# A change to a kernel

A Trainium2 kernel in raw Bass. Each change is traced through the code before it is run; then its result is given, and at the end why.

## The inputs

From the reference program:

~~~python
D_MODEL = 1024
BATCH = 1
SEQ = 1024
DEPTH = 1
DEC_BATCH = 8
DEC_SEQ = 8
PAST_LEN = 2048
PAGE_SIZE = 128
HEAD_DIM = 64
N_HEADS = 8
N_KV_HEADS = 2
ATTN_WIDTH = N_HEADS * HEAD_DIM
KV_WIDTH = N_KV_HEADS * HEAD_DIM
ROPE_DIM = HEAD_DIM // 4
ROPE_THETA = 500000.0
IDX_HEADS = 8
IDX_DIM = 64
TOPK_MAX = 256
QBLK = 128
POOL_WIDTH = D_MODEL - ATTN_WIDTH
POOL_WINDOWS = (2, 4, 8, 16)
POOL_GROUP = POOL_WIDTH // len(POOL_WINDOWS)
POOL_STATE = max(POOL_WINDOWS) - 1
MIX_WIDTH = POOL_WIDTH + ATTN_WIDTH
IN_SPLITS = (POOL_WIDTH, ATTN_WIDTH, KV_WIDTH, KV_WIDTH, IDX_HEADS * IDX_DIM, IDX_DIM, IDX_HEADS)
IN_WIDTH = POOL_WIDTH + ATTN_WIDTH + 2 * KV_WIDTH + IDX_HEADS * IDX_DIM + IDX_DIM + IDX_HEADS
N_GROUPS = 4
EXPERTS_PER_GROUP = 8
N_EXPERTS = N_GROUPS * EXPERTS_PER_GROUP
EXPERT_TOPK = 2
EXPERT_HIDDEN = 256
MOE_BLOCK = 128
NORM_EPS = 1e-6
kernel_name = 'hybrid_pool_dsa_hmoe_step'
_drawn_inputs = setup_inputs
def setup_inputs(seed: int = 0) -> dict:
    key = jax.random.key(seed)
    ks = jax.random.split(key, 24)
    n_pages = PAST_LEN // PAGE_SIZE
    n_pool = (DEC_BATCH * n_pages * 5) // 4
    f32 = jnp.float32
    nrm = lambda k, shape, s: jax.random.normal(k, shape, f32) * s
    page_table = jax.random.permutation(ks[6], n_pool)[:DEC_BATCH * n_pages].reshape(DEC_BATCH, n_pages).astype(jnp.int32)
    return {
        'x_prompt': nrm(ks[0], (BATCH, SEQ, D_MODEL), 1.0),
        'x_sample': nrm(ks[1], (DEC_BATCH, DEC_SEQ, D_MODEL), 1.0),
        'cache_k': nrm(ks[2], (DEPTH, n_pool, PAGE_SIZE, N_KV_HEADS, HEAD_DIM), 1.0),
        'cache_v': nrm(ks[3], (DEPTH, n_pool, PAGE_SIZE, N_KV_HEADS, HEAD_DIM), 1.0),
        'cache_idx_k': nrm(ks[4], (DEPTH, n_pool, PAGE_SIZE, IDX_DIM), 1.0),
        'state_pool': nrm(ks[5], (DEPTH, DEC_BATCH, POOL_STATE, POOL_WIDTH), 1.0),
        'page_table': page_table,
        'norm_mix_g': 1.0 + nrm(ks[7], (DEPTH, D_MODEL), 0.05),
        'w_in': nrm(ks[8], (DEPTH, D_MODEL, IN_WIDTH), D_MODEL ** -0.5),
        'pool_w': nrm(ks[9], (DEPTH, len(POOL_WINDOWS), POOL_GROUP, POOL_GROUP), POOL_GROUP ** -0.5),
        'pool_scale': 1.0 + nrm(ks[10], (DEPTH, POOL_WIDTH), 0.1),
        'w_out': nrm(ks[11], (DEPTH, MIX_WIDTH, D_MODEL), MIX_WIDTH ** -0.5),
        'norm_ffn_g': 1.0 + nrm(ks[12], (DEPTH, D_MODEL), 0.05),
        'router_group_w': nrm(ks[13], (DEPTH, D_MODEL, N_GROUPS), D_MODEL ** -0.5),
        'router_group_b': nrm(ks[14], (DEPTH, N_GROUPS), 0.01),
        'router_expert_w': nrm(ks[15], (DEPTH, D_MODEL, N_EXPERTS), D_MODEL ** -0.5),
        'router_expert_b': nrm(ks[16], (DEPTH, N_EXPERTS), 0.01),
        'expert_w_gate': nrm(ks[17], (DEPTH, N_EXPERTS, D_MODEL, EXPERT_HIDDEN), D_MODEL ** -0.5),
        'expert_w_up': nrm(ks[18], (DEPTH, N_EXPERTS, D_MODEL, EXPERT_HIDDEN), D_MODEL ** -0.5),
        'expert_w_down': nrm(ks[19], (DEPTH, N_EXPERTS, EXPERT_HIDDEN, D_MODEL), EXPERT_HIDDEN ** -0.5),
        'final_norm_g': 1.0 + nrm(ks[20], (D_MODEL,), 0.05),
    }
def setup_inputs(seed=0):
    import zlib
    import numpy as np
    out = dict(_drawn_inputs(seed))
    spreads = {}
    factors = {'router_group_b': 3.865, 'router_expert_b': 3.827}
    for name, (base, spread) in spreads.items():
        noise = np.random.default_rng([zlib.crc32(name.encode()), seed]).standard_normal(out[name].shape)
        drawn = base * np.exp(spread * noise) if base else spread * noise
        out[name] = __import__('jax').numpy.asarray(drawn.astype(out[name].dtype))
    for name, factor in factors.items():
        out[name] = (out[name] * factor).astype(out[name].dtype)
    return out
~~~

## The kernel

This version passes the check below. Parts that the changes do not touch are left out, as marked.

~~~python
from contextlib import ExitStack
import numpy as np
import concourse.bass as bass
from concourse import mybir
F32 = mybir.dt.float32
BF16 = mybir.dt.bfloat16
U32 = mybir.dt.uint32
I32 = mybir.dt.int32
ALU = mybir.AluOpType
ACT = mybir.ActivationFunctionType
AX = mybir.AxisListType
P = 128
D = 1024
KC = D // P
SEQ = 1024
NT = SEQ // P
SB, ST = 8, 8
SR = SB * ST
NTOK = SEQ + SR
TILES = NT + 1
PAST, PAGE = 2048, 128
# ... lines 22 to 27 stand in the diff
TOPK = 256
NIN = 1864
CU, CQ, CK, CV, CQI, CKI, CWI = 0, 512, 1024, 1152, 1280, 1792, 1856
WINDOWS = (2, 4, 8, 16)
# ... lines 32 to 40 left out
SCALE = HD ** -0.5
# ... lines 42 to 51 left out
CC = {}
_at = 0
for _n, _w in (("ident", P), ("dmask", P), ("tri", P), ("ones", P), ("cos", TILES * ROPE), ("sin", TILES * ROPE),
               ("pinv", 4 * 16), ("iota", NE), ("tailmask", ST), ("diag", ST), ("tokid", TILES), ("pmod", 1), ("eps", 1), ("z", 1)):
    CC[_n] = (_at, _at + _w)
    _at += _w
NCONST = _at
def constants():
    c = np.zeros((P, NCONST), np.float32)
    def put(name, a):
        lo, hi = CC[name]
        a = np.asarray(a, np.float32)
        c[:a.shape[0], lo:hi] = a.reshape(a.shape[0], -1)
    r = np.arange(P)
    put("ident", np.eye(P))
    put("dmask", np.where(r[None, :] <= r[:, None], 0.0, -BIG))
    put("tri", (r[:, None] < r[None, :]))
    put("ones", np.ones((P, P)))
    half = ROPE // 2
    inv = np.power(np.float32(500000.0), -np.arange(half, dtype=np.float32) / np.float32(half)).astype(np.float32)
    pos = np.zeros((TILES, P), np.float32)
    pos[:NT] = np.arange(SEQ).reshape(NT, P)
    pos[NT, :SR] = PAST + np.arange(SR) % ST
    ang = (pos[:, :, None] * inv).astype(np.float32)
    co, si = np.cos(ang), np.sin(ang)
    put("cos", np.concatenate([co, co], -1).transpose(1, 0, 2))
    put("sin", np.concatenate([-si, si], -1).transpose(1, 0, 2))
    put("pinv", np.tile(np.stack([1.0 / np.minimum(np.arange(16) + 1, w) for w in WINDOWS]).reshape(1, -1), (P, 1)))
# ... lines 80 to 86 stand in the diff
    put("eps", np.full((P, 1), EPS))
    s = np.zeros((SR, SB, NH, ST), np.float32)
    for b in range(SB):
        for t in range(ST):
            s[b * ST + t, b, :, t] = 1.0
# ... lines 92 to 94 left out
def program(nc, x_prompt, x_sample, cache_k, cache_v, cache_idx_k, state_pool, page_table, norm_mix_g, w_in,
# ... lines 96 to 100 left out
    with ctx:
        def sem(name):
            return ctx.enter_context(nc.semaphore(name))
        TOTAL = 53200
        mem = ctx.enter_context(nc.sbuf_tensor("mem", [P, TOTAL], F32))
        ps = ctx.enter_context(nc.psum_tensor("ps", [P, 8, 512], F32))
        at = [0]
        def cut(n, shape=None, dt=F32):
            lo = at[0]
            at[0] += n
            assert at[0] <= TOTAL, at[0]
            v = mem[:, lo:lo + n]
            if dt is not F32:
                v = v.bitcast(dt)
            if shape:
                names = "abcd"[:len(shape)]
                v = v.rearrange(f"p ({' '.join(names)}) -> p {' '.join(names)}", **dict(zip(names, shape)))
            return v
        con = cut(NCONST)
        selb = cut(SB * SR // 2, (SB, SR), BF16)
        stat = cut(256)
        gb = cut(D)
        psc = cut(4)
        early = at[0]
        kT = cut(NTOK)
        q_at = at[0]
        qT = cut(4 * NTOK, (4, NTOK))
        kiT = cut(NTOK)
        V = cut(TILES * P, (TILES, P))
        mix_at = at[0]
        mixP = cut(4 * NTOK, (4, NTOK))
        mask_at_word = at[0]
        mask = cut(36 * P // 2, None, BF16)
        kin = mask.bitcast(F32)[:, 3 * P // 2:3 * P // 2 + 2 * SLOTS * HD].rearrange("p (a s d) -> p a s d", a=2, s=SLOTS)
        SC = cut(33 * P)
        junk = cut(512, None, BF16)
        selG = cut(512, None, BF16)
        selT = cut(512, None, BF16)
# ... lines 139 to 148 stand in the diff
        qiT = cut(2 * 512, (2, 4, P))
        u2 = cut(2 * 4 * (P + HALO), (2, 4, P + HALO))
        uS = cut(4 * SB * (ST + HALO), (4, SB, ST + HALO))
        xb = cut(3 * D, (3, D))
        xnT = cut(2 * D, (2, KC, P))
        Z = cut(ZS * HD, (ZS, HD))
# ... lines 155 to 161 left out
        at[0] = persistent
# ... lines 163 to 165 left out
        SCs = cut(LS)
        sG = cut(LS // 2, None, BF16)
        sT = cut(LS // 2, None, BF16)
        sJ = cut(LS // 2, None, BF16)
# ... lines 170 to 177 stand in the diff
        hb = cut(2 * D, (2, D))
        x2 = cut(2 * D, (2, D))
        x2T = cut(D, (KC, P))
        Osb = cut(512)
        mixA = cut(512, (4, P))
        at[0] = region
        mixS = cut(4 * SR, (4, SR))
        Os = cut(P)
        KTs = cut(LS)
        Ps = cut(LS)
# ... lines 188 to 190 left out
        Vnew = rl[:, :, :].rearrange("p a n -> p (a n)")[0:ST, :].rearrange("t (b n) -> t b n", b=SB)
        assert at[0] <= TOTAL
        at[0] = early
        rows_at = TOTAL - 2 * OSLOTS * D
        wgu, wdn = [], []
        for start, end in ((q_at, mix_at), (mask_at_word, rl_end), (rows_at, rows_at + OSLOTS * D),
                           (rows_at + OSLOTS * D, rows_at + 2 * OSLOTS * D)):
            at[0] = start
            wgu.append(cut(2 * KC * HID, (2, KC, HID)))
            wdn.append(cut(2 * D, (2, D)))
            assert at[0] <= end
        at[0] = persistent + 1400
# ... lines 203 to 206 left out
        assert at[0] <= TOTAL
        hc = cut(TILES * D, (TILES, D))
        sq = cut(D // 2, None, BF16)
        assert at[0] <= rows_at
        at[0] = rows_at
        o1 = cut(OSLOTS * D, (OSLOTS, D))
        o2 = cut(OSLOTS * D, (OSLOTS, D))
        at[0] = mix_at
        ob = cut(2 * D, (2, D))
        assert at[0] <= mask_at_word
        def const(name, rows=P):
            lo, hi = CC[name]
            return con[0:rows, lo:hi]
        def ident(n):
            return con[0:n, CC["ident"][0]:CC["ident"][0] + n]
        def cs(name, i, rows):
            lo = CC[name][0] + i * ROPE
            return con[0:rows, lo:lo + ROPE]
        def rows(i):
            return SR if i == NT else P
        ssq, std, rstd = stat[:, 0:9], stat[:, 9:18], stat[:, 18:27]
        lo_, hi_, mid_, midh_ = (stat[:, 30 + 7 * j:37 + 7 * j] for j in range(4))
        cnt_, t1_, t2_, need_ = (stat[:, 219 + 7 * j:226 + 7 * j] for j in range(4))
# ... lines 230 to 236 stand in the diff
        ssq3, std3, rstd3 = stat[:, 192:201], stat[:, 201:210], stat[:, 210:219]
        rt_at = [0]
        def rcut(n, dt=F32):
# ... lines 240 to 259 left out
        cntE, ovE, ovS, ovX, ovT = (rcut(NE) for _ in range(5))
        OS, DB, DF = (rcut(2 * TILES) for _ in range(3))
# ... lines 262 to 268 left out
        assert rt_at[0] <= 1400
# ... lines 270 to 285 left out
        w_dram = nc.dram_tensor("index_weights", (SR, NH), F32, kind="Internal").ap()
# ... lines 287 to 296 left out
        PART = {"T0": 0, "T1": 1, "U": 2, "Q": 3, "QI": 4, "KV": 5, "S0": 6, "S1": 7}
        order = [("T0", "state"), ("T0", ("x", 0)), ("T1", ("x", 0))]
        score_steps = {}
        m = 0
        for n in range(TILES + 1):
            if n < TILES:
                order += [(q, n) for q in ("U", "Q", "KV", "QI")]
            if n + 1 < TILES:
                order += [("T0", ("x", n + 1)), ("T1", ("x", n + 1))]
            if n:
                order += [("T0", ("q", n - 1)), ("T1", ("qi", n - 1)), ("T0", ("k", n - 1)), ("T1", ("pool", n - 1))]
                if n - 1 in (0, TILES - 1):
                    order += [("T0", ("u", n - 1))]
                i = ORDER[n - 1]
                score_steps[n - 1] = []
                if 2 <= i < NT:
                    for lo in range(0, P * (i + 1), 512):
                        for h in range(NH):
                            score_steps[n - 1].append((m, lo, min(512, P * (i + 1) - lo), h))
# ... lines 316 to 327 stand in the diff
            return ([("OT", i)] if i < NT else []) + [
                ("OP", i, 0), ("OP", i, 1), ("SQ", i), ("NM", i), ("XR", i, 0), ("XR", i, 1), ("LG", i), ("RK", i)]
        def step(kind, idx):
            return [(kind,) + divmod(idx, NH)] if idx < NT * NH else []
        tasks = step("S", 0) + step("S", 1) + step("S", 2) + step("T", 0)
        for i in range(NT):
            for h in range(NH):
                tasks += step("S", i * NH + h + 3) + step("T", i * NH + h + 1)
# ... lines 336 to 375 left out
        for b in range(SB):
# ... lines 377 to 379 left out
            if b:
                tks("o", b - 1)
            if b + 2 < SB:
# ... lines 383 to 393 stand in the diff
            use[tag] = seen
        def claim(pe, tag, q, key):
            if use[tag, q, key]:
                pe.wait_ge(emptied[tag + q], use[tag, q, key])
        def settle(pe, tag):
            for q, n in use[tag].items():
                pe.wait_ge(emptied[tag + q], n)
        def take(eng, tag, q, key):
            eng.wait_ge(filled[tag + q], use[tag, q, key] + 1)
        def copied(eng, tag, q, key):
            eng.wait_ge(emptied[tag + q], use[tag, q, key] + 1)
# ... lines 405 to 410 left out
        init_done = sem("init_done")
# ... lines 412 to 415 left out
        state_out = sem("state_out")
        wscr_out, wsc_in, pt_in = sem("index_weights_out"), sem("index_weights_in"), sem("page_table_in")
        pidx_ready = sem("page_rows_ready")
# ... lines 419 to 424 stand in the diff
        xr_in, h_out, x2_out = ([sem(f"{n}{s}") for s in range(2)] for n in ("residual_in", "h_out", "x2_out"))
        ssq2_ready, std2_ready, x2_ready, A_ready, ASUM_ready = (
            sem("ssq2_ready"), sem("std2_ready"), sem("x2_ready"), sem("A_ready"), sem("ASUM_ready"))
# ... lines 428 to 467 left out
        def _(sp):
            sp.dma_start(con[:, :], const_table).then_inc(consts_in, 16)
# ... lines 470 to 480 left out
            sp.dma_start(psc[:, :], pool_scale[0].rearrange("(g c) -> c g", g=4),
                         allow_slow_non_contiguous=True).then_inc(small_in, 16)
            for c in range(SPP):
                sp.dma_start(pt_i[c:P:SPP, :], page_table.rearrange("b j -> j b"),
                             allow_slow_non_contiguous=True).then_inc(pt_in, 16)
            sp.dma_start(pool_sample[0, :, 0:HALO - ST, :], state_pool[0, :, ST:HALO, :]).then_inc(state_out, 16)
            for n in range(2, TILES):
                if n >= 3:
                    take(sp, "1", "T1", ("x", n - 3))
                rows_in(n)
                if n == 2:
# ... lines 492 to 500 stand in the diff
                src = w_out[0, 512 + 256 * g:512 + 256 * g + 256, :].rearrange("(h d) n -> d h n", d=HD)
                sp.dma_start(wout[HD * g:HD * g + HD, 4:8, :], src).then_inc(wout_in, 16)
            sp.dma_start(rw[:, :, 0:NG], router_group_w[0].rearrange("(c p) n -> p c n", p=P)).then_inc(rw_in, 16)
# ... lines 504 to 510 left out
            def tail(i):
                s, r = i % 2, rows(i)
                copied(sp, "2b", "M", ("OP", i, 1))
# ... lines 514 to 528 left out
            def weights(e, w):
                for half, src in ((0, gate_k), (1, up_k)):
                    sp.dma_start(wgu[w][:, half], dyn(src, e)).then_inc(we_in[w], 16)
# ... lines 532 to 534 left out
            copied(sp, "2c", "PV", SB - 1)
# ... lines 536 to 571 left out
        def _(pool):
            steps = [0]
            def link(ins):
                steps[0] += 1
# ... lines 576 to 582 stand in the diff
            pool.wait_ge(init_done, 4)
            pool.wait_ge(head_select_in, 16)
            link(pool.tensor_copy(selb[0:SR].rearrange("p b r -> p (b r)"), sumA[0:SR, 0:SB * SR]))
            pool.tensor_copy(mask[:, 0:P], const("dmask")).then_inc(init_done, 1)
            pool.tensor_copy(mask[:, 2 * P:3 * P], const("dmask")).then_inc(init_done, 1)
# ... lines 588 to 591 left out
            def rope(n):
                i = ORDER[n]
                r = rows(i)
                copied(pool, "1", "QI", n)
                z = Z[0:r, 0:19, :]
                c = cs("cos", i, r).unsqueeze(1).broadcast_to([r, 19, ROPE])
                s = cs("sin", i, r).unsqueeze(1).broadcast_to([r, 19, ROPE])
                hf = ROPE // 2
                link(pool.tensor_tensor(rt1[0:r], z[:, :, 0:ROPE], c, ALU.mult))
                link(pool.tensor_tensor(rt2[0:r, :, 0:hf], z[:, :, hf:ROPE], s[:, :, 0:hf], ALU.mult))
                link(pool.tensor_tensor(rt2[0:r, :, hf:ROPE], z[:, :, 0:hf], s[:, :, hf:ROPE], ALU.mult))
# ... lines 603 to 610 left out
            def pooling(n):
                i = ORDER[n]
                copied(pool, "1", "U", n)
                if i == NT:
                    T = ST + HALO
# ... lines 616 to 627 left out
                g4 = slice(0, 4)
                link(pool.tensor_tensor(cutv(sa, g4, 1, T), cutv(u, g4, 1, T), cutv(u, g4, 0, T - 1), ALU.add))
                g3 = slice(1, 4)
                link(pool.tensor_tensor(cutv(sb_, g3, 3, T), cutv(sa, g3, 3, T), cutv(sa, g3, 1, T - 2), ALU.add))
                g2 = slice(2, 4)
                link(pool.tensor_tensor(cutv(sa, g2, 7, T), cutv(sb_, g2, 7, T), cutv(sb_, g2, 3, T - 4), ALU.add))
                link(pool.tensor_tensor(cutv(sb_, 3, 15, T), cutv(sa, 3, 15, T), cutv(sa, 3, 7, T - 8), ALU.add))
                if n:
                    take(pool, "1", "T1", ("pool", n - 1))
                for g, w in enumerate(WINDOWS):
# ... lines 638 to 642 left out
                    else:
                        lo = CC["pinv"][0] + 16 * g
                        pool.tensor_tensor(d[:, g, 0:16], src[:, g, HALO:HALO + 16], con[:, lo:lo + 16], ALU.mult)
                        link(pool.tensor_scalar(d[:, g, 16:P], src[:, g, HALO + 16:T], 1.0 / w, None, ALU.mult))
# ... lines 647 to 653 stand in the diff
            norm_weight(1)
            for n in range(TILES):
                rope(n)
                pooling(n)
                if n + 2 < TILES:
                    norm_weight(n + 2)
                if n == 0:
                    pool.wait_ge(pt_in, 16 * SPP)
                    pool.tensor_scalar(pidx, pt_i, float(SPP), const("pmod")[:, 0:1], ALU.mult, ALU.add).then_inc(pidx_ready, 1)
                if n == 4:
# ... lines 664 to 678 stand in the diff
            link(pool.memset(zslots, 0))
            pool.dma_start(slot_dram[0:NBLK * CAP].rearrange("(p c) k -> p (c k)", p=P), zero).then_inc(slots_cleared, 16)
            per = OVB * CAP * D // (P * 512)
            pool.dma_start(eo_dram[NE * CAP:NBLK * CAP, :].rearrange("(p c) n -> p (c n)", p=P).rearrange("p (c n) -> p c n", c=per),
                           zslots.bitcast(F32)[:, 0:512].unsqueeze(1).broadcast_to([P, per, 512])).then_inc(slots_cleared, 16)
# ... lines 684 to 714 left out
            pool.dma_start(slot_tok[0:CAP, 0:NE].bitcast(I32), slot_dram[0:NE * CAP, 0:1].rearrange("(c p) k -> p (c k)", p=CAP),
                           allow_slow_non_contiguous=True).then_inc(slots_in, 16)
# ... lines 717 to 729 left out
            with pool.If(some > 0):
# ... lines 731 to 736 left out
                pool.dma_start(slot_tok[0:CAP, NE:NBLK].bitcast(I32),
                               slot_dram[NE * CAP:NBLK * CAP, 0:1].rearrange("(c p) k -> p (c k)", p=CAP),
                               allow_slow_non_contiguous=True).then_inc(ov_slots, 16)
# ... lines 740 to 759 left out
        def _(pe):
            mm = nc.tensor.matmul
            tr = nc.tensor.transpose
            def x_turn(n):
                r = rows(ORDER[n])
                pe.wait_ge(xn_ready, n + 1)
                for c in range(2):
# ... lines 767 to 769 left out
                    ins.then_inc(filled[f"1T{c}"], 1)
            def project(n):
# ... lines 772 to 783 left out
                ins.then_inc(filled["1U"], 1)
                for part, spans in (("Q", ((CQ, CK, 0),)), ("KV", ((CK, CQI, 0), (CKI, NIN, CQI - CK))), ("QI", ((CQI, CKI, 0),))):
# ... lines 786 to 790 left out
                    ins.then_inc(filled["1" + part], 1)
            def z_turn(n):
# ... lines 793 to 798 left out
                ins.then_inc(filled["1T0"], 1)
# ... lines 800 to 806 left out
                ins.then_inc(filled["1T1"], 1)
# ... lines 808 to 810 left out
                ins.then_inc(filled["1T0"], 1)
            def pool_out(n):
# ... lines 813 to 816 left out
                claim(pe, "1", "T1", ("pool", n))
                for g in range(4):
                    ins = mm(ps[:, 1, g * r:(g + 1) * r], pw[:, g, :], dT[:, g * r:(g + 1) * r], start=True, stop=True)
                ins.then_inc(filled["1T1"], 1)
            def u_turn(n):
                claim(pe, "1", "T0", ("u", n))
                for g in range(4):
                    if ORDER[n] == NT:
                        ins = tr(ps[0:SR, 0, g * P:(g + 1) * P], uC[:, g, :], ident(P))
                    else:
                        ins = tr(ps[0:HALO, 0, g * P:(g + 1) * P], u2[:, ORDER[n] % 2, g, P:P + HALO], ident(P))
                ins.then_inc(filled["1T0"], 1)
            def scores(n):
                i = ORDER[n]
                copied(pe, "1", "T1", ("qi", n))
                copied(pe, "1", "T0", ("k", n))
                for m, lo, w, h in score_steps[n]:
                    hf = HD * (h % 2)
                    claim(pe, "1", f"S{m % 2}", ("s", m))
                    mm(ps[:, 6 + m % 2, 0:w], qiT[hf:hf + HD, i % 2, h // 2, :], kiT[hf:hf + HD, lo:lo + w],
                       start=True, stop=True).then_inc(filled[f"1S{m % 2}"], 1)
            pe.wait_ge(consts_in, 32)
            pe.wait_ge(state_in, 16)
            claim(pe, "1", "T0", "state")
            for g in range(4):
                ins = tr(ps[:, 0, g * SB * HALO:(g + 1) * SB * HALO], stt_in[0:SB * HALO, g * P:(g + 1) * P], ident(SB * HALO))
            ins.then_inc(filled["1T0"], 1)
# ... lines 844 to 856 left out
            settle(pe, "1")
            pe.drain().then_inc(phase1, 1)
            pe.wait_ge(phase1, 4)
# ... lines 860 to 890 stand in the diff
                    pe.wait_ge(sec_done, SB)
                    pe.nop().then_inc(filled["2aACC"], 1)
            ki_turn(0)
# ... lines 894 to 903 left out
            def q_k(i, h):
                part = h % 2
                g, w = h // GH, P * (i + 1)
                claim(pe, "2b", f"A{part}", ("S", i, h))
                for lo in range(0, w, 512):
                    e = min(512, w - lo)
                    ins = mm(ps[:, 2 * part + lo // 512, 0:e], qT[HD * g:HD * (g + 1), h % GH, i * P:(i + 1) * P],
                             kT[HD * g:HD * (g + 1), lo:lo + e], start=True, stop=True)
                ins.then_inc(filled[f"2bA{part}"], 1)
            def p_turn(i, h):
                pe.wait_ge(s_exp, i * NH + h + 1)
                for c in range(0, i + 1, 4):
                    part = pt_use["T", i, h, c]
                    claim(pe, "2b", f"PT{part}", ("T", i, h, c))
                    for j in range(c, min(c + 4, i + 1)):
                        ins = tr(ps[:, 4 + part, (j - c) * P:(j - c + 1) * P], Sm[:, (i * NH + h) % 3, j * P:(j + 1) * P], ident(P))
                    ins.then_inc(filled[f"2bPT{part}"], 1)
            def p_v(i, h):
                if h == 0:
                    claim(pe, "2b", "O", ("V", i))
                g = h // GH
                for c in range(0, i + 1, 4):
                    copied(pe, "2b", f"PT{pt_use['T', i, h, c]}", ("T", i, h, c))
                for j in range(i + 1):
                    ins = mm(ps[:, 6, h * HD:(h + 1) * HD], PT[:, h % 2, j, :], V[:, j, g * HD:(g + 1) * HD],
                             start=(j == 0), stop=(j == i))
                ins.then_inc(av_done, 1)
                if h == NH - 1:
                    pe.wait_ge(av_done, (i + 1) * NH)
                    pe.nop().then_inc(filled["2bO"], 1)
            def tail(t):
# ... lines 935 to 944 left out
                elif kind == "OP":
# ... lines 946 to 950 left out
                    for k in range(8):
                        if k < 4:
                            lhs = mixP[:, k, tok]
                        else:
                            lhs = mixS[:, k - 4, :] if i == NT else mixA[:, k - 4, :]
# ... lines 956 to 971 left out
                ins.then_inc(filled["2bM"], 1)
# ... lines 973 to 981 left out
            for q in ("A0", "A1", "PT0", "PT1", "O"):
                pe.wait_ge(emptied["2b" + q], use["2b"][q])
            pe.wait_ge(emptied["2bM"], use["2b", "M", ("OP", NT, 0)])
# ... lines 985 to 988 left out
            def keys(b):
                s = b % 2
                pe.wait_ge(K_in[s], 16 * (b // 2 + 1))
                for c in range(4):
# ... lines 993 to 996 left out
                    ins.then_inc(filled[f"2cTK{part}"], 1)
            def scores_of(b):
                claim(pe, "2c", "SS", b)
                smv = smask[0:SR, 0:PAST].rearrange("r (p s) -> r s p", s=SLOTS)
                lhs = QB[:, b].rearrange("p g h t -> p (g h t)")
# ... lines 1002 to 1010 left out
                ins.then_inc(filled["2cSS"], 1)
            def probs_turn(b):
                copied(pe, "2c", "SS", b)
                for c in range(3):
# ... lines 1015 to 1022 left out
                    ins.then_inc(filled[f"2cTK{part}"], 1)
            def values(b):
# ... lines 1025 to 1030 left out
                mm(ps[0:SR, 7, 0:P], PTs[0:ST, SLOTS, :], Vnew[:, b, :], start=False, stop=True).then_inc(filled["2cPV"], 1)
            def out_turn(b):
# ... lines 1033 to 1035 left out
                tr(ps[:, 5 + part, 0:SR], Os[0:SR, :], ident(SR)).then_inc(filled[f"2cTK{part}"], 1)
# ... lines 1037 to 1054 left out
            mm(ps[:, 7, 0:NE], const("ones"), ASUM[:, :], start=True, stop=True).then_inc(filled["2bM"], 1)
# ... lines 1056 to 1128 left out
        def _(act):
            fn = nc.scalar.activation
            def copy(out, in_, scale=1.0):
                return fn(out, in_, ACT.Copy, scale=scale)
            def four(v, r):
                return v[:, 0:4 * r].rearrange("p (g t) -> p g t", g=4)
            def root(n):
                r = rows(ORDER[n])
                act.wait_ge(ssq_ready, n + 1)
                fn(std[0:r, n:n + 1], ssq[0:r, n:n + 1], ACT.Sqrt, scale=1.0 / D, bias=const("eps", r)).then_inc(std_ready, 1)
            def scale_rows(n):
                r = rows(ORDER[n])
                act.wait_ge(rstd_ready, n + 1)
                copy(xb[0:r, n % 3, :], xb[0:r, n % 3, :], scale=rstd[0:r, n:n + 1]).then_inc(xs_ready, 1)
            def keep_xT(n):
                r = rows(ORDER[n])
                for c in range(2):
                    take(act, "1", f"T{c}", ("x", n))
                    copy(xnT[:, n % 2, 4 * c:4 * c + 4, 0:r], ps[:, c, :].rearrange("p (g t) -> p g t", g=4)[:, :, 0:r])\
                        .then_inc(emptied[f"1T{c}"], 1)
            def keep_u(n):
                i = ORDER[n]
                r = rows(i)
                take(act, "1", "U", n)
                if n >= 2:
                    act.wait_ge(d_ready, n - 1)
                u = four(ps[:, PART["U"], :], r)
                if i == NT:
                    copy(uC, u)
                    copy(uS[:, :, :, HALO:HALO + ST], u.rearrange("p g (b t) -> p g b t", b=SB)).then_inc(emptied["1U"], 1)
                else:
                    if i:
                        act.wait_ge(emptied["1U"], n)
                        copy(u2[:, i % 2, :, 0:HALO], u2[:, (i - 1) % 2, :, P:P + HALO])
                    else:
                        act.wait_ge(init_done, 4)
                    copy(u2[:, i % 2, :, HALO:HALO + P], u).then_inc(emptied["1U"], 1)
            def keep_rows(n):
                i = ORDER[n]
                r = rows(i)
                if n:
                    act.wait_ge(kv_out, 48 * n)
                    take(act, "1", "T0", ("k", n - 1))
                take(act, "1", "Q", n)
                copy(Z[0:r, 0:8, :].rearrange("p (b g) d -> p g b d", g=NKV),
                     ps[0:r, PART["Q"], :].rearrange("p (g b d) -> p g b d", g=NKV, b=GH)).then_inc(emptied["1Q"], 1)
                take(act, "1", "KV", n)
                kv = ps[0:r, PART["KV"], :]
                copy(Z[0:r, 8:10, :].rearrange("p a d -> p (a d)"), kv[:, 0:P])
                copy(V[0:r, i, :], kv[:, P:2 * P])
                copy(Z[0:r, 18, :], kv[:, 2 * P:2 * P + HD])
                copy(W[0:r, i, :], kv[:, 2 * P + HD:2 * P + HD + NH], scale=(NH ** -0.5) * (HD ** -0.5)).then_inc(emptied["1KV"], 1)
                take(act, "1", "QI", n)
                copy(Z[0:r, 10:18, :].rearrange("p a d -> p (a d)"), ps[0:r, PART["QI"], :]).then_inc(emptied["1QI"], 1)
            def keep_z(n):
                i = ORDER[n]
                r = rows(i)
                tok = slice(i * P, i * P + r)
                take(act, "1", "T0", ("q", n))
# ... lines 1188 to 1194 stand in the diff
                copy(kT[:, tok], ps[:, 0, 0:r])
                copy(kiT[:, tok], ps[:, 0, r:2 * r]).then_inc(emptied["1T0"], 1)
                take(act, "1", "T1", ("pool", n))
                if n == 0:
                    act.wait_ge(small_in, 32)
                for g in range(4):
                    ins = copy(mixP[:, g, tok], ps[:, 1, g * r:(g + 1) * r], scale=psc[:, g:g + 1])
                ins.then_inc(emptied["1T1"], 1)
                if n == 0:
                    take(act, "1", "T0", ("u", n))
                    copy(stt_in[0:SR, :], ps[0:SR, 0, :]).then_inc(emptied["1T0"], 1)
                    copied(act, "1", "T0", ("u", n))
                    for b in range(SB):
                        act.dma_start(pool_sample[0, b, HALO - ST:HALO, :], stt_in[b * ST:(b + 1) * ST, :]).then_inc(u_out, 16)
                if n == TILES - 1:
                    take(act, "1", "T0", ("u", n))
                    act.wait_ge(u_out, 16 * SB)
                    copy(stt_in[0:HALO, :], ps[0:HALO, 0, :]).then_inc(emptied["1T0"], 1)
                    copied(act, "1", "T0", ("u", n))
                    act.dma_start(pool_prompt[0, 0], stt_in[0:HALO, :]).then_inc(u_out, 16)
                    act.wait_ge(u_out, 16 * (SB + 1))
            def relus(n):
                for m, lo, w, h in score_steps[n]:
# ... lines 1218 to 1220 left out
                    fn(rl[:, m % 2, 0:w], ps[:, 6 + m % 2, 0:w], ACT.Relu).then_inc(emptied[f"1S{m % 2}"], 1)
            act.wait_ge(consts_in, 32)
            take(act, "1", "T0", "state")
            copy(uS[:, :, :, 0:HALO], ps[:, 0, 0:4 * SB * HALO].rearrange("p (g b t) -> p g b t", g=4, b=SB))\
                .then_inc(emptied["1T0"], 1)
# ... lines 1226 to 1241 left out
                    keep_rows(n)
                if n:
                    relus(n - 1)
            act.drain().then_inc(phase1, 1)
# ... lines 1246 to 1269 stand in the diff
                kind, i = t[0], t[1]
                r, s = rows(i), i % 2
                if kind == "OT":
                    take(act, "2b", "M", t)
                    copy(mixA[:, :, :], four(ps[:, 7, :], P)).then_inc(emptied["2bM"], 1)
                elif kind == "SQ":
                    copied(act, "2b", "M", ("OP", i, 1))
# ... lines 1277 to 1279 left out
                    fn(x2[0:r, s, :], hb[0:r, s, :], ACT.Square, accum_out=ssq2[0:r, i:i + 1]).then_inc(ssq2_ready, 1)
                    act.wait_ge(ssq2_ready, i + 1)
                    fn(std2[0:r, i:i + 1], ssq2[0:r, i:i + 1], ACT.Sqrt, scale=1.0 / D, bias=const("eps", r)).then_inc(std2_ready, 1)
                elif kind == "XR":
                    take(act, "2b", "M", t)
                    copy(x2T[:, 4 * t[2]:4 * t[2] + 4, 0:r], four(ps[:, 7, :], r)).then_inc(emptied["2bM"], 1)
                elif kind == "LG":
                    act.wait_ge(logits_split, i + 1)
                    fn(gexp[0:r, :], G8[0:r, 0:NG], ACT.Exp, bias=r1[0:r, 0:1], accum_out=r1[0:r, 2:3])
                    fn(r1[0:r, 3:4], r1[0:r, 1:2], ACT.Exp).then_inc(gexp_ready, 1)
            for t in tasks:
                kind, i = t[0], t[1]
                if kind == "S":
                    h, w = t[2], P * (i + 1)
                    probs = Sm[:, (i * NH + h) % 3, 0:w]
                    act.wait_ge(s_masked, i * NH + h + 1)
                    fn(probs, probs, ACT.Exp, bias=nb[:, h:h + 1], scale=SCALE,
                       accum_out=esum[:, 8 * (i % 2) + h:8 * (i % 2) + h + 1]).then_inc(s_exp, 1)
                elif kind == "T":
# ... lines 1299 to 1302 left out
                    if i * NH + h >= 2:
                        act.wait_ge(av_done, i * NH + h - 1)
                    copy(PT[:, h % 2, 0:n, :], ps[:, 4 + part, 0:n * P].rearrange("p (j q) -> p j q", q=P))\
# ... lines 1306 to 1313 left out
            def keep_keys(b):
                for c in (2, 3):
                    part = tk_use["k", b, c]
                    take(act, "2c", f"TK{part}", ("k", b, c))
                    copy(KTs[:, 512 * c:512 * (c + 1)], ps[:, 5 + part, :]).then_inc(emptied[f"2cTK{part}"], 1)
# ... lines 1319 to 1322 left out
            def keep_probs(b):
                for c in range(3):
# ... lines 1325 to 1328 left out
                    if c < 2:
                        copy(PTs[:, 8 * c:8 * c + 8, :], ps[:, 5 + part, :].rearrange("p (a t) -> p a t", a=8)).then_inc(emptied[f"2cTK{part}"], 1)
                    else:
                        copy(PTs[0:ST, SLOTS, :], ps[0:ST, 5 + part, 0:SR]).then_inc(emptied[f"2cTK{part}"], 1)
            def keep_values(b):
# ... lines 1334 to 1337 left out
                copy(Os[0:SR, :], ps[0:SR, 7, 0:P], scale=seinv[:, b:b + 1]).then_inc(emptied["2cPV"], 1)
# ... lines 1339 to 1362 left out
            def silu(q, u):
# ... lines 1364 to 1367 left out
                fn(sg[:, s, :], ps[:, 2 + s, 0:2 * CAP], ACT.Silu).then_inc(silu_ready, 1)
            def keep_xgT(q, u):
                act.wait_ge(xT_filled[0], q * WSLOTS + (u + 1))
                copy(xgT[:, u % 2, 0:4, :], four(ps[:, 0, :], CAP)).then_inc(xT_emptied[0], 1)
            def keep_out(q, u):
# ... lines 1373 to 1376 left out
                copy(ob[0:CAP, s, 0:512], ps[0:CAP, 5, :]).then_inc(dn_emptied[0], 1)
# ... lines 1378 to 1395 left out
            with act.If(some > 0):
                act.nop().then_inc(ov_out, 16)
                with act.Fori(0, OVB) as j:
                    act.wait_ge(ov_pe, j * 3 + 5)
                    fn(sg[:, 0, :], ps[:, 2, 0:2 * CAP], ACT.Silu).then_inc(ov_act, 1)
# ... lines 1401 to 1406 left out
            for i in range(TILES):
# ... lines 1408 to 1411 left out
                fn(sq[0:r, :], hc[0:r, i, :], ACT.Square, accum_out=ssq3[0:r, i:i + 1]).then_inc(ssq3_ready, 1)
                act.wait_ge(ssq3_ready, i + 1)
                fn(std3[0:r, i:i + 1], ssq3[0:r, i:i + 1], ACT.Sqrt, scale=1.0 / D, bias=const("eps", r)).then_inc(std3_ready, 1)
        @block.vector
        def _(dve):
            v = nc.vector
            steps = [0]
            def link(ins):
                steps[0] += 1
                ins.then_inc(dve_step, 1)
                dve.wait_ge(dve_step, steps[0])
# ... lines 1423 to 1508 left out
            def halvings(group, c0, times):
                base, per = steps[0], len(group) + 4
                with dve.Fori(0, times // 2) as it:
                    for half in range(2):
                        run(halve(group, c0, dve_step, it * (2 * per) + (base + half * per)))
# ... lines 1514 to 1531 left out
            def advance(work, pieces, long):
                for _ in range(pieces):
# ... lines 1534 to 1551 left out
                if n and score_steps[n - 1]:
                    add_scores(n - 1)
            dve.drain().then_inc(phase1, 1)
            halvings(near, 0, ITERS - sum(EARLY.values()))
# ... lines 1556 to 1562 stand in the diff
            dve.wait_ge(phase2a, 3)
            link(v.memset(ASUM[:, :], 0.0))
            for k in range(2):
                link(v.tensor_scalar(behind[:, :, k], const("tokid"), float(NBLK * CAP + k * NTOK), None, ALU.add))
# ... lines 1567 to 1570 left out
            dve.wait_ge(init_done, 6)
            def route(i):
                r = rows(i)
                v.tensor_tensor(L[0:r, :], ps[0:r, 7, 0:36], bias36[0:r, :], ALU.add).then_inc(emptied["2bM"], 1)
                copied(dve, "2b", "M", ("LG", i))
# ... lines 1576 to 1579 left out
                link(v.tensor_scalar(oh4[0:r, :], const("iota", r)[:, 0:NG], r1[0:r, 4:5], None, ALU.is_equal))
                link(v.tensor_scalar(oh4[0:r, :], oh4[0:r, :], -1.0, BIG, ALU.add, ALU.mult))
                pen = oh4[0:r, :].unsqueeze(2).broadcast_to([r, NG, EPG])
# ... lines 1583 to 1589 left out
                for k in range(2):
                    link(v.tensor_scalar(OH[0:r, k, :], const("iota", r), EF[0:r, i, k:k + 1], None, ALU.is_equal))
# ... lines 1592 to 1616 left out
            def tail(t):
                kind, i = t[0], t[1]
                r, s = rows(i), i % 2
                if kind == "OP":
                    take(dve, "2b", "M", t)
                    dve.wait_ge(xr_in[s], 16 * (i // 2 + 1))
                    half = hb[0:r, s, 512 * t[2]:512 * t[2] + 512]
                    v.tensor_tensor(half, ps[0:r, 7, :], half, ALU.add).then_inc(emptied["2bM"], 1)
# ... lines 1625 to 1644 left out
            for t in tasks:
# ... lines 1646 to 1659 left out
                elif kind == "T":
                    h = t[2]
                    if i >= 4:
# ... lines 1663 to 1665 left out
                        if i * NH + h >= 2:
                            dve.wait_ge(av_done, i * NH + h - 1)
                        v.tensor_copy(PT[:, h % 2, 4:4 + n, :], ps[:, 4 + part, 0:n * P].rearrange("p (j q) -> p j q", q=P))\
                            .then_inc(emptied[f"2bPT{part}"], 1)
                elif kind == "V":
                    if t[2] == NH - 1:
# ... lines 1672 to 1674 left out
                        dve.wait_ge(s_exp, (i + 1) * NH)
# ... lines 1676 to 1809 left out
def kernel(**inputs):
# ... lines 1811 to 1814 left out
    table, spread = constants()
# ... lines 1816 to 1824 left out
~~~

## The check

Each version is built for the chip and then run in the instruction-level simulator with its race detector on. The run must end, and the outputs must be finite and agree with the reference within bounds. A version can fail by a data race, a semaphore race, a deadlock, NaN or inf, wrong values, a read of memory that it has not written, or a refusal by the build. The simulator fills memory that was never written with NaN and refuses most reads of bytes that still belong to an earlier tile.

## Change 1, to the kernel above

~~~diff
--- before.py
+++ after.py
@@ -22,6 +22,7 @@
 NPG = PAST // PAGE
 SLOTS = PAST // P
 LS = PAST + ST
+HLS = PAST // 2 + ST
 HD, NH, NKV = 64, 8, 2
 GH = NH // NKV
 ROPE = 16
@@ -80,7 +81,7 @@
     put("iota", np.tile(np.arange(NE)[None], (P, 1)))
     rs = np.arange(SR)
     put("tailmask", np.where(np.arange(ST)[None] <= (rs % ST)[:, None], 0.0, -BIG))
-    put("diag", ((rs % ST)[:, None] == np.arange(ST)[None]))
+    put("diag", ((r % ST)[:, None] == np.arange(ST)[None]))
     tok = np.arange(TILES)[None] * P + r[:, None]
     put("tokid", np.minimum(tok, NTOK - 1))
     put("pmod", (r % (P // NPG))[:, None])
@@ -139,10 +140,9 @@
         rl = cut(2 * 512, (2, 512))
         rl_end = at[0]
         W = cut(TILES * 8, (TILES, 8))
-        QS = cut(NH * SR, (SB, NH, ST))
+        QD = cut(SB * P, (SB, 2, NH, ST))
         uC = SC[:, 0:4 * SR].rearrange("p (g t) -> p g t", g=4)
         Ztwice = SC[:, 1024:2048].rearrange("p (h a d) -> p h a d", h=NH, a=2)
-        WS = cut(SB * SR, (SB, SR))
         QB = cut(SB * SR, (SB, 2, GH, ST))
         persistent = at[0]
         win = cut(KC * NIN, (KC, NIN))
@@ -170,8 +170,10 @@
         smask = cut(LS // 2, None, BF16)
         region = at[0]
         kiTs = cut(2 * 1024, (2, 8, P))
-        rs = cut(2 * LS, (2, LS))
+        rs = cut(2 * HLS, (2, HLS))
         zslots = cut(NBLK * 16, None, I32)
+        WD = cut(SB * (P + ST))
+        assert at[0] <= TOTAL
         at[0] = region
         Sm = cut(3 * 1024, (3, 1024))
         PT = cut(2 * 1024, (2, 8, P))
@@ -230,7 +232,7 @@
         mx, nb = stat[:, 60:68], stat[:, 68:76]
         esum, einv = stat[:, 76:92], stat[:, 92:108]
         ssq2, std2, rstd2 = stat[:, 108:117], stat[:, 117:126], stat[:, 126:135]
-        wsc = stat[0:SR, 135:143]
+        wsc = stat[:, 135:143]
         pt_i = stat[:, 143:151].bitcast(I32)
         pidx = stat[:, 151:159].bitcast(U32)
         smx, snb, sesum, seinv = (stat[0:SR, 160 + 8 * j:168 + 8 * j] for j in range(4))
@@ -316,12 +318,12 @@
                             order += [(f"S{m % 2}", ("s", m))]
                             m += 1
         n_scores = m
-        P2A = {"ACC": 0, "TR": 5, "PS0": 6, "PS1": 7}
-        orderA = [("TR", (0, 0)), ("TR", (0, 1))]
+        P2A = {"ACC": 0, "TR0": 3, "TR1": 4, "PS0": 5, "PS1": 6, "PS2": 7}
+        orderA = [("TR0", 0), ("TR1", 0)]
         for b in range(SB):
-            orderA += [(f"PS{(5 * b + q) % 2}", (b, q)) for q in range(5)]
+            orderA += [(f"PS{q}", b) for q in range(3)]
             if b + 1 < SB:
-                orderA += [("TR", (b + 1, 0)), ("TR", (b + 1, 1))]
+                orderA += [("TR0", b + 1), ("TR1", b + 1)]
         orderA += [("ACC", 0)]
         P2B = {"A0": 0, "A1": 2, "PT0": 4, "PT1": 5, "O": 6, "M": 7}
         def tail_tasks(i):
@@ -383,11 +385,17 @@
                 tks("k", b + 2)
             orderC.append(("PV", b))
         tks("o", SB - 1)
+        SAME = {"2aACC": "1Q", "2aTR0": "1T0", "2aTR1": "1T1", "2aPS0": "1S0", "2aPS1": "1S1", "2aPS2": "1U"}
         filled, emptied, use = {}, {}, {}
         for tag, parts, seq in (("1", PART, order), ("2a", P2A, orderA), ("2b", P2B, orderB), ("2c", P2C, orderC)):
+            seen = {}
             for q in parts:
-                filled[tag + q], emptied[tag + q] = sem(f"filled_{tag}_{q}"), sem(f"emptied_{tag}_{q}")
-            seen = {}
+                if tag + q in SAME:
+                    before = SAME[tag + q]
+                    filled[tag + q], emptied[tag + q] = filled[before], emptied[before]
+                    seen[q] = use[before[:1]][before[1:]]
+                else:
+                    filled[tag + q], emptied[tag + q] = sem(f"filled_{tag}_{q}"), sem(f"emptied_{tag}_{q}")
             for q, key in seq:
                 use[tag, q, key] = seen.get(q, 0)
                 seen[q] = seen.get(q, 0) + 1
@@ -419,6 +427,7 @@
         ki_in = [sem(f"ki_in{s}") for s in range(2)]
         far_step, sample_step = sem("far_step"), sem("sample_step")
         sec_done, smask_ready = sem("weighted_done"), sem("smask_ready")
+        weights_spread = sem("weights_spread")
         phase2a = sem("phase2a_done")
         wout_in, rw_in, gb_in = sem("wout_in"), sem("router_in"), sem("ffn_norm_in")
         s_masked, s_exp, av_done = sem("scores_masked"), sem("probs_ready"), sem("values_summed")
@@ -492,9 +501,10 @@
                     copied(sp, "1", "KV", 0)
                     sp.dma_start(w_dram, W[0:SR, NT, :]).then_inc(wscr_out, 16)
                     sp.wait_ge(wscr_out, 16)
-                    for h in range(NH):
-                        sp.dma_start(wsc[h * ST:(h + 1) * ST, :], w_dram.rearrange("(b t) h -> h t b", t=ST)[h],
-                                     allow_slow_non_contiguous=True).then_inc(wsc_in, 16)
+                    for a in range(2):
+                        for h in range(NH):
+                            sp.dma_start(wsc[a * SR + h * ST:a * SR + (h + 1) * ST, :], w_dram.rearrange("(b t) h -> h t b", t=ST)[h],
+                                         allow_slow_non_contiguous=True).then_inc(wsc_in, 16)
             sp.wait_ge(phase1, 4)
             sp.dma_start(wout[:, 0:4, :], w_out[0, 0:512, :].rearrange("(g c) n -> c g n", c=P)).then_inc(wout_in, 16)
             for g in range(NKV):
@@ -576,7 +586,7 @@
                 ins.then_inc(pool_step, 1)
                 pool.wait_ge(pool_step, steps[0])
             pool.memset(u2[:, 0, :, 0:HALO], 0.0).then_inc(init_done, 1)
-            pool.memset(WS[:, :, :], 0.0).then_inc(init_done, 1)
+            pool.memset(QD[:, :, :, :, :], 0.0).then_inc(init_done, 1)
             pool.memset(QB[:, :, :, :, :], 0.0).then_inc(init_done, 1)
             pool.memset(mask[:, 0:3 * P], 0.0).then_inc(init_done, 1)
             pool.wait_ge(consts_in, 32)
@@ -647,7 +657,7 @@
                 pool.tensor_tensor(d, d, cutv(u, g4, HALO, T), ALU.subtract).then_inc(d_ready, 1)
             def index_keys(b):
                 if b >= 2:
-                    take(pool, "2a", "TR", (b - 2, 1))
+                    take(pool, "2a", "TR1", b - 2)
                 pool.indirect_dma_start(kin[:, b % 2].rearrange("p s d -> p (s d)"), None, ci_rows,
                                         bass.IndirectOffsetOnAxis(ap=pidx[:, b:b + 1], axis=0)).then_inc(ki_in[b % 2], 16)
             norm_weight(0)
@@ -664,15 +674,19 @@
                     pool.wait_ge(pidx_ready, 1)
                     index_keys(0)
                     index_keys(1)
-            pool.wait_ge(wsc_in, 16 * NH)
-            for b in range(SB):
-                link(pool.tensor_scalar(WS[0:SR, b, b * ST:(b + 1) * ST], const("diag", SR), wsc[:, b:b + 1], None, ALU.mult))
             for g in range(NKV):
                 q0 = qT[HD * g:HD * (g + 1), :, SEQ:NTOK].rearrange("p h (b t) -> p b h t", b=SB)
                 link(pool.tensor_copy(QB[HD * g:HD * (g + 1), :, g, :, :], q0))
             pool.wait_ge(kv_out, 48 * TILES)
             pool.drain().then_inc(phase1, 1)
             pool.wait_ge(phase1, 4)
+            link(pool.memset(WD[:, :], 0.0))
+            pool.wait_ge(wsc_in, 32 * NH)
+            for a in range(2):
+                half = slice(a * SR, (a + 1) * SR)
+                spread = WD[half, :].rearrange("p (b n) -> p b n", b=SB)[:, :, a * SR:a * SR + ST]
+                pool.tensor_tensor(spread, con[half, CC["diag"][0]:CC["diag"][1]].unsqueeze(1).broadcast_to([SR, SB, ST]),
+                                   wsc[half, :].unsqueeze(2).broadcast_to([SR, SB, ST]), ALU.mult).then_inc(weights_spread, 1)
             for b in range(2, SB):
                 index_keys(b)
             zero = zslots[:, 0:NBLK * CAP // P * 16]
@@ -860,31 +874,31 @@
             def ki_turn(b):
                 pe.wait_ge(ki_in[b % 2], 16 * (b // 2 + 1))
                 for c in range(2):
-                    claim(pe, "2a", "TR", (b, c))
+                    claim(pe, "2a", f"TR{c}", b)
                     for j in range(4):
                         a = 2 * (4 * c + j)
-                        ins = tr(ps[:, 5, j * P:(j + 1) * P], kin[:, b % 2, a:a + 2, :].rearrange("p s d -> p (s d)"), ident(P))
-                    ins.then_inc(filled["2aTR"], 1)
+                        ins = tr(ps[:, 3 + c, j * P:(j + 1) * P], kin[:, b % 2, a:a + 2, :].rearrange("p s d -> p (s d)"), ident(P))
+                    ins.then_inc(filled[f"2aTR{c}"], 1)
             def s_scores(b):
-                copied(pe, "2a", "TR", (b, 1))
-                for q in range(5):
-                    part = (5 * b + q) % 2
-                    claim(pe, "2a", f"PS{part}", (b, q))
-                    if q < 4:
-                        c, sp_ = q // 2, q % 2
-                        hf = HD * sp_
-                        mm(ps[0:SR, 6 + part, :], QS[hf:hf + HD, b].rearrange("p h t -> p (h t)"),
-                           kiTs[hf:hf + HD, b % 2, 4 * c:4 * c + 4, :].rearrange("p j k -> p (j k)"),
-                           start=True, stop=True).then_inc(filled[f"2aPS{part}"], 1)
+                lhs = QD[:, b].rearrange("p a h t -> p (a h t)")
+                for q in range(3):
+                    if q < 2:
+                        copied(pe, "2a", f"TR{q}", b)
+                    claim(pe, "2a", f"PS{q}", b)
+                    if q < 2:
+                        keys = kiTs[:, b % 2, 4 * q:4 * q + 4, :].rearrange("p j k -> p (j k)")
+                        mm(ps[:, 5 + q, :], lhs, keys, start=True, stop=True).then_inc(filled[f"2aPS{q}"], 1)
                     else:
-                        mm(ps[0:SR, 6 + part, 0:ST], QS[0:HD, b].rearrange("p h t -> p (h t)"),
-                           kiT[0:HD, SEQ + b * ST:SEQ + (b + 1) * ST], start=True, stop=True).then_inc(filled[f"2aPS{part}"], 1)
+                        mm(ps[:, 7, 0:ST], lhs, kiT[:, SEQ + b * ST:SEQ + (b + 1) * ST],
+                           start=True, stop=True).then_inc(filled["2aPS2"], 1)
             def weighted(b):
-                for q in range(5):
-                    copied(pe, "2a", f"PS{(5 * b + q) % 2}", (b, q))
-                for q in range(5):
-                    w = 512 if q < 4 else ST
-                    ins = mm(ps[0:SR, q, 0:w], WS[0:SR, b, :], rs[0:SR, b % 2, 512 * q:512 * q + w],
+                if b == 0:
+                    pe.wait_ge(weights_spread, 2)
+                lhs = WD[:, b * P:(b + 1) * P]
+                for q in range(3):
+                    copied(pe, "2a", f"PS{q}", b)
+                    w = 512 if q < 2 else ST
+                    ins = mm(ps[:, q, 0:w], lhs, rs[:, b % 2, 512 * q:512 * q + w],
                              start=(b == 0), stop=(b == SB - 1))
                 ins.then_inc(sec_done, 1)
                 if b == SB - 1:
@@ -1188,7 +1202,12 @@
                 copy(qT[:, :, tok], four(ps[:, 0, :], r)).then_inc(emptied["1T0"], 1)
                 take(act, "1", "T1", ("qi", n))
                 if i == NT:
-                    copy(QS[:, :, :, :].rearrange("p b h t -> p h b t"), ps[:, 1, :].rearrange("p (h b t) -> p h b t", h=NH, b=SB)).then_inc(emptied["1T1"], 1)
+                    act.wait_ge(init_done, 4)
+                    for a in range(2):
+                        half = slice(a * HD, (a + 1) * HD)
+                        ins = copy(QD[half, :, a, :, :].rearrange("p b h t -> p h b t"),
+                                   ps[half, 1, :].rearrange("p (h b t) -> p h b t", h=NH, b=SB))
+                    ins.then_inc(emptied["1T1"], 1)
                 else:
                     copy(qiT[:, i % 2], four(ps[:, 1, :], r)).then_inc(emptied["1T1"], 1)
                 take(act, "1", "T0", ("k", n))
@@ -1246,24 +1265,24 @@
             act.wait_ge(phase1, 4)
             def keep_ki(b):
                 for c in range(2):
-                    take(act, "2a", "TR", (b, c))
-                    copy(kiTs[:, b % 2, 4 * c:4 * c + 4, :], four(ps[:, 5, :], P)).then_inc(emptied["2aTR"], 1)
+                    take(act, "2a", f"TR{c}", b)
+                    copy(kiTs[:, b % 2, 4 * c:4 * c + 4, :], four(ps[:, 3 + c, :], P)).then_inc(emptied[f"2aTR{c}"], 1)
             keep_ki(0)
             for b in range(SB):
-                for q in range(5):
-                    part, w = (5 * b + q) % 2, 512 if q < 4 else ST
-                    take(act, "2a", f"PS{part}", (b, q))
+                for q in range(3):
+                    w = 512 if q < 2 else ST
+                    take(act, "2a", f"PS{q}", b)
                     if b >= 2 and q == 0:
                         act.wait_ge(sec_done, b - 1)
-                    fn(rs[0:SR, b % 2, 512 * q:512 * q + w], ps[0:SR, 6 + part, 0:w], ACT.Relu).then_inc(emptied[f"2aPS{part}"], 1)
+                    fn(rs[:, b % 2, 512 * q:512 * q + w], ps[:, 5 + q, 0:w], ACT.Relu).then_inc(emptied[f"2aPS{q}"], 1)
                 if b + 1 < SB:
                     keep_ki(b + 1)
             take(act, "2a", "ACC", 0)
             inorder = SCs[0:SR, 0:PAST].rearrange("r (p s) -> r s p", s=SLOTS)
-            for q in range(4):
-                a = 8 * (q // 2) + q % 2
-                copy(inorder[:, a:a + 7:2, :], ps[0:SR, q, :].rearrange("r (s p) -> r s p", s=4))
-            copy(SCs[0:SR, PAST:LS], ps[0:SR, 4, 0:ST]).then_inc(emptied["2aACC"], 1)
+            for a in range(2):
+                for q in range(2):
+                    copy(inorder[:, 8 * q + a:8 * q + a + 7:2, :], ps[a * SR:(a + 1) * SR, q, :].rearrange("r (s p) -> r s p", s=4))
+            copy(SCs[0:SR, PAST:LS], ps[0:SR, 2, 0:ST]).then_inc(emptied["2aACC"], 1)
             act.drain().then_inc(phase2a, 1)
             act.wait_ge(phase2a, 3)
             def tail(t):
@@ -1556,7 +1575,7 @@
             middle = prompt_group((5,))
             run(bound(middle, 3))
             halvings(middle, 3, ITERS)
-            take(dve, "2a", "TR", (SB - 1, 1))
+            take(dve, "2a", "TR1", SB - 1)
             admit_group(near, 0)
             admit_group(middle, 3)
             dve.wait_ge(phase1, 4)
~~~

### Trace

1. Hunks in order.
- `HLS = PAST // 2 + ST` = 1032.
- "diag" gets 128 rows (`r % ST`) instead of 64.
- `QS` (512 words) and `WS` (512) become `QD = cut(SB * P, ...)`, 1024 words.
- `rs` shrinks from 4112 to 2064 words; `zslots` moves down; `WD` (8*136 = 1088 words) is new.
- `wsc` covers 128 partitions.
- `P2A` becomes ACC banks 0-2, TR0 bank 3, TR1 bank 4, PS0-2 banks 5-7.
- `SAME` makes the 2a parts reuse phase 1 semaphores, with starting counts.
- `weights_spread` is a new semaphore.
- SP issues 16 `wsc` DMAs instead of 8.
- Pool clears `QD` in place of `WS`; `index_keys` waits on TR1.
- The weight spread moves from `WS` before phase 1's end to `WD` after it.
- PE, ACT and DVE loops of phase 2a follow the new parts.

2. Space. `QD` replaces exactly 512+512 words, so `QB` and `persistent` keep their addresses. The 2a region goes from 2048+4112+zslots to 2048+2064+zslots+1088, which is 960 words smaller. The peak cannot rise.

3. Are the shared counts right? `seen[q] = use[before[:1]][before[1:]]` for "2aTR0" reads `use["1"]["T0"]`, the final phase 1 total; `use[tag] = seen` has set it by then. `seen` is a fresh dict for each tag, so `use["1"]` is not altered. For U the total is 9, so PS2's first key is 9 and its last 16. `claim(pe, "2a", "PS2", 0)` waits for `emptied["1U"]` >= 9, which the nine `keep_u` calls give, one each. T1 has x, qi and pool for each of nine tiles, 27; `keep_xT` and `keep_z` increment `emptied["1T1"]` 27 times. T0 has state, 9 x, 9 q, 9 k and two u, 30, and ACT increments it for each. Q is 9, so `take(act, "2a", "ACC", 0)` waits for 10, which PE's `pe.nop().then_inc(filled["2aACC"], 1)` supplies after `sec_done` reaches 8. S0 and S1 get one increment per relu. The counts agree.

4. Can a shared semaphore be met by the wrong increments? Each filled name is incremented by PE and each emptied name by ACT, in both phases, and PE runs `settle(pe, "1")` before 2a. DVE's `take(dve, "2a", "TR1", SB - 1)` stands before its `phase1` wait, but needs 27+8 = 35 fills of T1, and the 35th is the b = 7 transpose alone. Its early place does no harm.

5. Initialisation of `QD`. Pool clears it in the second of the four memsets that increment `init_done`; ACT's `act.wait_ge(init_done, 4)` precedes the copies. The four memsets come before any Pool wait, so there is no cycle. For a = 0, partitions 0-63 fill columns 0-63 of each b; for a = 1, partitions 64-127 fill columns 64-127. The source `ps[half, 1, :]` has 512 = 8*8*8 columns, already duplicated over both halves, since the old `QS[hf:hf + HD]` read both. The zero quarters stay from the memset. The PE reads after `phase1` reaches 4.

6. Scores. `lhs = QD[:, b]` is [128, 128] and contiguous; keys are `kiTs[:, b % 2, 4q:4q+4]`, [128, 512]. Row a*64+h*8+t receives the keys of slot half a. One 512-column fp32 output fills one bank, 5 or 6. For q = 2, `kiT[:, SEQ+b*ST...]` has both halves written by `copy(kiT[:, tok], ...)`-style copies over all partitions, so rows 64-127 of bank 7 are a finite duplicate. Reads of `kiTs` half q follow `copied(pe, "2a", f"TR{q}", b)`.

7. Reuse hazards. ACT's `keep_ki(b+1)` overwrites the slot read by `s_scores(b-1)`; ACT has by then taken PS2 of b, and matmuls complete in order as the Trainium skill's TensorE page says. For `rs`, at b = 2 ACT waits `sec_done` >= 1, after `weighted(0)`; at b = 7 for >= 6, after `weighted(5)`. Slot b%2 is free both times. All 128 partitions of 0:512, 512:1024 and 1024:1032 are written before `weighted` reads them, through `copied(... f"PS{q}", b)`. Banks 5-7 are guarded by claims; banks 0-2 are touched by PE only until ACC. Three accumulation groups sit in three different banks, so no `first_mm` clears another's bits, per the Trainium skill's PSUM page.

8. `WD` arithmetic. `spread` writes word 136b + 64a + t; `lhs` starts at 128b, so the column is 64a + 8b + t. At b = 0, a = 0: 0-7. At b = 3, a = 1: 408+64 = 472, minus 384 = 88 = 64+24. At b = 7, a = 1: 1016 to 1023, column 120-127, below 1024. Does another b's entry intrude into the window? For b-1, a = 1 the top word is 136b-65, below 128b for b <= 7; for b+1 the first word is 136b+136, beyond the window. Everything else is zero from the linked memset. Row 64a+8h+t' holds diag(t', t) times `wsc[64a+8h+t', b]`, the intended weight.

9. Ordering of `WD`. The memset follows `pool.wait_ge(phase1, 4)`, so `win` and other phase 1 tenants are done; the link orders it before the two products. `wsc_in` needs 32*8 = 256 = 16 DMAs * 16, the full sum. Each product adds 1 to `weights_spread`, and PE waits for 2, which no partial completion gives. Input shapes are [64, 8, 8] on both sides, both inputs start in the same quadrant, and no PSUM is involved for Pool. `SP` issues the DMAs without waiting for anything that Pool does after its `wsc_in` wait, so no deadlock arises. "diag" now has rows 64-127 through `put`.

10. `kin` reuse. `index_keys(b)` takes TR1 of b-2; PE transposes c = 0 before c = 1, and completion is in order, so both reads are over. ACT's two halves of `kiTs` come from banks 3 and 4, each claimed separately. The DVE wait covers the overlap of `kin` with `mask` at b = 7.

11. Gather back. Keys `2*(4c+j)+half` equal 8q+2j+a; the slice `8 * q + a:8 * q + a + 7:2` gives 9, 11, 13, 15 at q = 1, a = 1. ACT reads PSUM partitions 64-127 and writes SBUF 0-63: same count, both starts on quadrant edges. The Trainium skill states no rule against differing starts there. Bank 2 rows 0-63 supply the tail columns.

12. New overlaps in the next phase. From `region`, `Sm` is 0-3071, `PT` 3072-5119, `hb` 5120-7167. `zslots` used to begin at 6160, under `hb` slot 1; it now begins at 4112, under `PT` slot 1, with `WD` after it reaching into `hb` slot 0. `WD`'s last reader is PE in `weighted(7)`, and `hb` slot 0 already lay over the old `rs` that PE read. ACT writes `PT` after `act.wait_ge(phase2a, 3)`. The DMAs that read `zslots` count on `slots_cleared`; the wait on it is in lines left out. PE, ACT and one more engine make three, and DVE shows no increment up to its own wait, which fits Pool being the third. Whether Pool waits `slots_cleared` first is not printed, and this stays a residual doubt.

13. Weighing. Counts, addresses, banks, initialisation and order all close on printed lines. The riskiest new access is PE's read of the skewed `WD`, closed by `pe.wait_ge(weights_spread, 2)` after a memset behind `phase1`. The moved `zslots` under `PT` is the one possible race, with no printed line showing it unordered. The forecast is a pass.

Verdict before the run: it passes the check (chance of passing: 83 in 100).

### Result

The version failed with a data race.

~~~text
RaceCondition: Serialization hazard (Pool instruction with Q7 core 0 reading SBUF partitions 64-79 then Pool instruction with Q7 core 4 reading SBUF partitions 64-79): the earlier instruction is Pool instruction #188 and engine Pool is only synchronized with Pool instructions through #186 when the current instruction issues; two Q7 cores both reading, or both writing, the same 16 SBUF partitions at the same time can corrupt data and hang the Pool engine (seen on trn2 hardware). Make the Pool engine wait for the earlier instruction's completion before it issues the current one.
Earlier instruction:
I-677 :  PL TensorTensor out=[dt.float32@mem_set+3451112:[[53200, 64], [136, 8], [1, 8]]] in=[dt.float32@mem_set+3405704:[[53200, 64], [0, 8], [1, 8]], dt.float32@mem_set+3406115:[[53200, 64], [1, 8], [0, 8]]] op=AluOpType.mult  update:S[weights_spread]++1
Current instruction:
I-681 :  PL DMACopy out=[dt.float32@mem_set+14688:[[53200, 128], [1, 1024]]] in=[dt.float32@in_cache_idx_k_set:[[1024, 1280], [1, 1024]], dt.uint32@mem_set+1333:[[53200, 128], [1, 1]], R[Pool_last_index_679]] queue=qPoolDynamic mode=Copy oob_is_err=True cce_op=AluOpType.bypass single_packet=False ant_dge_precooked=False  update:S[ki_in0]+=16
~~~

## Trying a fix

Pool #188, I-677, reads 64 partitions at column 3406115 - 64*53200 = 1315, `wsc`: the a = 1 product, where core 0 takes 64-79. I-681 reads offsets at column 1333, 18 past `wsc`: `pidx[:, 2:3]`, so it is `index_keys(2)`, and over 128 partitions core 4 takes 64-79. Pool is synchronized only through #186, the linked memset. The change dropped `link` from the products; `.then_inc(weights_spread, 1)` makes PE wait, never Pool. Pool has to see both products complete before `for b in range(2, SB)`. A wait for 2 there does this and keeps PE's signal. It also covers the later `zslots` memset. Between the products no wait is needed: their cores 0-3 use disjoint partitions. The printed half-range `QB` and `selb` copies keep `link`.

~~~diff
--- before.py
+++ after.py
@@ -688,4 +688,5 @@
                 pool.tensor_tensor(spread, con[half, CC["diag"][0]:CC["diag"][1]].unsqueeze(1).broadcast_to([SR, SB, ST]),
                                    wsc[half, :].unsqueeze(2).broadcast_to([SR, SB, ST]), ALU.mult).then_inc(weights_spread, 1)
+            pool.wait_ge(weights_spread, 2)
             for b in range(2, SB):
                 index_keys(b)
~~~

The two products are the only increments of `weights_spread`, so a count of 2 means both are complete before the gather of b = 2 issues. Both precede the wait on Pool, so it cannot deadlock, and PE's wait for 2 on the same semaphore is undisturbed. No space or other count changes. The remaining risk is a fault hidden so far, such as `zslots` under `PT` or the shared semaphores; the printed lines show none, so a pass is likely. Chance of passing: 85 in 100.

The patched version passed the check.

The run confirms that the wait cures the race the message reported, though the patched version was not run on a chip. Both products are now complete before `index_keys(2)`, and `link` and PE's wait stay as they were. The patch gives up only the overlap of the products with the gathers and other Pool work that follow them. The printed lines show no other place to mend.

## Why change 1 failed

Consecutive Pool instructions are no barrier between the Q7 cores, as the Trainium skill's GPSIMD page says. The message adds that two cores both reading the same 16 partitions is already a fault, even at different words. The cores are counted from the operand's start partition.

Before the change every `WS` product went through `link` and started at partition 0, ahead of the drain and the `phase1` wait.

A chip would be exposed as well: the message gives corruption and a Pool hang as seen on trn2.

The trace in hindsight. Step 9 is where the fault was missed, by omission. It rested on "PE waits for 2, which no partial completion gives", which is true and orders the reader of `WD`, but says nothing of the next Pool instruction.

The printed hunk shows the removed products wrapped in `link(...)` and the new ones bare, followed directly by `for b in range(2, SB)` and `index_keys(b)`. The products' start at partition 64 is also new: `half = slice(a * SR, (a + 1) * SR)`. The `QB` copies in the same hunk already start there at g = 1, but under `link`.

Step 10 checked `index_keys` only for reuse of `kin`, without asking what its `TR1` wait proves about Pool's own work. Step 13 repeated the mistake by naming PE's wait as what closes the riskiest access. Its claims that order closes on printed lines and that `zslots` is the one possible race were false for the same reason.

The doubt about `zslots` in step 12 was no reported fault; the patched version keeps that layout and passes. The sums of steps 2, 3, 8 and 11 hold.

To carry over. Either of the two may be the one that starts at a partition other than 0. A change that drops a `link` or moves an instruction calls for this check again. A wait for its completion on another engine orders nothing on Pool, unless Pool in turn waits for something that engine does after that wait.
